# A change to a kernel

A Trainium2 kernel in Tile. Each change is traced through the code before it is run; then its result is given, and at the end why.

## The inputs

From the reference program:

~~~python
D_MODEL = 2048
BATCH = 1
SEQ = 256
DEPTH = 1
MEM_LEN = 256
D_MIX = 2 * D_MODEL
GM_WIDTH = D_MODEL // 2 * 2 // 2 * 2 // 2
GM_WIDTH = D_MIX // 2
GM_GROUPS = 4
GM_CHUNK = 128
SSM_WIDTH = D_MIX - GM_WIDTH
SSM_HEADDIM = 64
SSM_HEADS = SSM_WIDTH // SSM_HEADDIM
SSM_GROUPS = 8
SSM_STATE = 128
SSM_CONV = 4
SSM_CHUNK = 128
SSM_CONV_CH = SSM_WIDTH + 2 * SSM_GROUPS * SSM_STATE
IN_COLS = 2 * GM_WIDTH + SSM_WIDTH + SSM_CONV_CH + SSM_HEADS
XA_HEADS = 4
XA_HEADDIM = D_MODEL // XA_HEADS
D_FF = 5632
EPS = 1e-6
kernel_name = "hybrid_gmlp_ssd_macaron_memxattn"
_drawn_inputs = setup_inputs
def setup_inputs(seed: int = 0) -> dict:
    key = jax.random.key(seed)
    ks = jax.random.split(key, 32)
    f32 = jnp.float32
    def nrm(k, shape, scale):
        return jax.random.normal(k, shape, f32) * scale
    def gain(k, shape):
        return 1.0 + 0.1 * jax.random.normal(k, shape, f32)
    L = DEPTH
    dt0 = jnp.exp(jax.random.uniform(ks[12], (L, SSM_HEADS), f32) * (np.log(0.1) - np.log(0.001)) + np.log(0.001))
    dt_bias = dt0 + jnp.log(-jnp.expm1(-dt0))
    return {
        "x": nrm(ks[0], (BATCH, SEQ, D_MODEL), 1.0),
        "mem": nrm(ks[1], (BATCH, MEM_LEN, D_MODEL), 1.0),
        "ffn1_norm": gain(ks[2], (L, D_MODEL)),
        "ffn1_w_gu": nrm(ks[3], (L, D_MODEL, 2 * D_FF), D_MODEL ** -0.5),
        "ffn1_w_down": nrm(ks[4], (L, D_FF, D_MODEL), D_FF ** -0.5),
        "mix_norm": gain(ks[5], (L, D_MODEL)),
        "w_in": nrm(ks[6], (L, D_MODEL, IN_COLS), D_MODEL ** -0.5),
        "gm_v_norm": gain(ks[7], (L, GM_WIDTH)),
        "gm_w_s": nrm(ks[8], (L, GM_GROUPS, GM_CHUNK, GM_CHUNK), GM_CHUNK ** -0.5),
        "gm_b_s": gain(ks[9], (L, GM_GROUPS, GM_CHUNK)),
        "ssm_conv_w": nrm(ks[10], (L, SSM_CONV, SSM_CONV_CH), SSM_CONV ** -0.5),
        "ssm_conv_b": nrm(ks[11], (L, SSM_CONV_CH), 0.02),
        "ssm_dt_bias": dt_bias,
        "ssm_a_log": jnp.log(jax.random.uniform(ks[13], (L, SSM_HEADS), f32, 1.0, 16.0)),
        "ssm_d": gain(ks[14], (L, SSM_HEADS)),
        "ssm_norm": gain(ks[15], (L, SSM_WIDTH)),
        "w_out": nrm(ks[16], (L, D_MIX, D_MODEL), D_MIX ** -0.5),
        "xa_norm": gain(ks[17], (L, D_MODEL)),
        "mem_norm": gain(ks[18], (L, D_MODEL)),
        "xa_w_q": nrm(ks[19], (L, D_MODEL, D_MODEL), D_MODEL ** -0.5),
        "xa_w_kv": nrm(ks[20], (L, D_MODEL, 2 * D_MODEL), D_MODEL ** -0.5),
        "xa_w_o": nrm(ks[21], (L, D_MODEL, D_MODEL), D_MODEL ** -0.5),
        "ffn2_norm": gain(ks[22], (L, D_MODEL)),
        "ffn2_w_gu": nrm(ks[23], (L, D_MODEL, 2 * D_FF), D_MODEL ** -0.5),
        "ffn2_w_down": nrm(ks[24], (L, D_FF, D_MODEL), D_FF ** -0.5),
        "final_norm": gain(ks[25], (D_MODEL,)),
    }
def setup_inputs(seed=0):
    import zlib
    import numpy as np
    out = dict(_drawn_inputs(seed))
    spreads = {}
    factors = {'ssm_conv_b': 3.972, 'xa_norm': 7.312, 'mem_norm': 5.096, 'ffn2_norm': 6.719}
    for name, (base, spread) in spreads.items():
        noise = np.random.default_rng([zlib.crc32(name.encode()), seed]).standard_normal(out[name].shape)
        drawn = base * np.exp(spread * noise) if base else spread * noise
        out[name] = __import__('jax').numpy.asarray(drawn.astype(out[name].dtype))
    for name, factor in factors.items():
        out[name] = (out[name] * factor).astype(out[name].dtype)
    return out
~~~

## The kernel

This version passes the check below. Parts that the changes do not touch are left out, as marked.

~~~python
from contextlib import ExitStack
import concourse.bass as bass
import concourse.tile as tile
from concourse import mybir
from concourse.masks import make_identity
from concourse._compat import with_exitstack
F32 = mybir.dt.float32
F32R = mybir.dt.float32r
U16 = mybir.dt.uint16
AF = mybir.ActivationFunctionType
ALU = mybir.AluOpType
AX = mybir.AxisListType
PSUM = bass.MemoryType.PSUM
DRAM = bass.MemoryType.DRAM
P = 128
D = 2048
S = 256
NT = S // P
DFF = 5632
GM = 2048
SSM = 2048
HEADS = 32
HD = 64
GROUPS = 8
REP = HEADS // GROUPS
CONV = 4
XH = 4
XD = D // XH
EPS = 1e-6
BIG = 3.0e38
NC = 512
KG = 4
KP = 2
LOG1P_TERMS = 9
C_FFN1, C_MIX, C_SSM, C_XA, C_MEM, C_FFN2 = (16 * i for i in range(6))
C_CW = 96
C_CB = C_CW + 128
C_GB = C_CB + 32
N_COLS = C_GB + 4
@with_exitstack
def hybrid_layer(ctx: ExitStack, tc: tile.TileContext, x, xt, mem, memt, w_gu1, w_dn1, w_in, w_s, w_out,
                 w_q, w_kv, w_o, w_gu2, w_dn2, cols, rows, gm_vn, fin, out):
    nc = tc.nc
    const = ctx.enter_context(tc.tile_pool(name="const", bufs=1))
    wraw = ctx.enter_context(tc.tile_pool(name="wraw", bufs=3))
    whigh = ctx.enter_context(tc.tile_pool(name="whigh", bufs=3))
    wlow = ctx.enter_context(tc.tile_pool(name="wlow", bufs=2))
    wsum = ctx.enter_context(tc.tile_pool(name="wsum", bufs=1))
    wshigh = ctx.enter_context(tc.tile_pool(name="wshigh", bufs=1))
    wslow = ctx.enter_context(tc.tile_pool(name="wslow", bufs=1))
    big = ctx.enter_context(tc.tile_pool(name="big", bufs=12))
    tmp = ctx.enter_context(tc.tile_pool(name="tmp", bufs=6))
    small = ctx.enter_context(tc.tile_pool(name="small", bufs=2))
    mm = ctx.enter_context(tc.tile_pool(name="mm", bufs=8, space=PSUM))
    dram = ctx.enter_context(tc.tile_pool(name="dram", bufs=1, space=DRAM))
    steps, put_off = [0], []
    def pe(ins):
        return tc.keep_in_program_order(ins)
    def matmul(out, lhsT, rhs, start=False, stop=False):
        return pe(nc.tensor.matmul(out, lhsT=lhsT, rhs=rhs, start=start, stop=stop))
    def transpose(out, in_, identity):
        return pe(nc.tensor.transpose(out=out, in_=in_, identity=identity))
    def later(fn, by=1, bankless=False):
        put_off.append((steps[0] + by, len(put_off), fn, bankless))
    def step(shut=False, of=1):
        steps[0] += of
        for job in sorted(put_off, key=lambda j: j[:2]):
            if job[0] <= steps[0] and (job[3] or not shut):
                put_off.remove(job)
                job[2]()
    def slot(shape, dtype, name):
        return big.tile(shape, dtype, name=name, tag="slot")
    def half_k(dtype, name):
        return tmp.tile([P, NC], dtype, name=name, tag="t2k")
    def side(name):
        return mm.tile([P, NC], F32, name=name, tag="bank")
    h = [const.tile([P, NT, NC], F32, name=f"h{n}") for n in range(4)]
    x_v = x.rearrange("(t p) d -> p t d", p=P)
    def x_load(i, queue=nc.sync):
        c = i * KP * P
        queue.dma_start(out=h[c // NC][:, :, c % NC:c % NC + KP * P], in_=x_v[:, :, c:c + KP * P])
    def turned_load(w, i, queue, to=None):
        to = half_k(F32, "turned").rearrange("p (k s) -> p k s", k=KP) if to is None else to
        queue.dma_start(out=to, in_=w[i * KP * P:(i + 1) * KP * P, :].rearrange("(k p) s -> p k s", p=P))
        return to
    x_turned = {0: turned_load(xt, 0, nc.scalar)}
    col = const.tile([P, N_COLS], F32, name="col")
    nc.sync.dma_start(out=col[:, :C_MIX], in_=cols[:, :C_MIX])
    x_turned[2] = turned_load(xt, 2, nc.scalar)
    warm = const.tile([P, 1], F32, name="warm")
    nc.vector.memset(warm, 0.0)
    nc.scalar.activation(warm, warm, AF.Silu)
    rowb = const.tile([P, 3, HEADS], F32, name="rowb")
    ident = const.tile([P, P], F32, name="ident")
    make_identity(nc, ident)
    ones = const.tile([P, P], F32, name="ones")
    nc.gpsimd.memset(ones, 1.0)
    neghalf = const.tile([P, NT], F32, name="neghalf")
    nc.gpsimd.memset(neghalf, -0.5)
    pair = const.tile([2 * HEADS, HEADS], F32, name="pair")
    nc.gpsimd.tensor_tensor(out=pair, in0=ident[:2 * HEADS, :HEADS], in1=ident[:2 * HEADS, HEADS:2 * HEADS], op=ALU.add)
    PLAIN = {(0, 0): 0, (0, 1): 1, (1, 0): 2, (1, 1): 3}
    FOR_SUMS = {(0, 0): 0, (1, 0): 1, (1, 1): 2, (0, 1): 3}
    def load(w, r0, cs, at, fine=False):
        raw = wraw.tile([P, 2 * KP, NC], F32, name="raw")
# ... lines 106 to 123 left out
    def behind(instructions):
        order = ExitStack()
        for ins in instructions:
            order.enter_context(tc.issue_after(ins))
        return order
    last_cast = []
    def high(pool, x, n):
        t = pool.tile([P, 2 * KP, NC], F32R, name="hi")
        with behind(last_cast):
            last_cast[:] = [nc.scalar.copy(out=t[:, :n], in_=x[:, :n]).ins]
        return t
    last_split = []
    def split_op(**kw):
        with behind(last_split):
            last_split[:] = [nc.vector.tensor_tensor(**kw).ins]
    def low(pool, x, hi, n):
        t = pool.tile([P, 2 * KP, NC], F32R, name="lo")
        split_op(out=t[:, :n], in0=x[:, :n], in1=hi[:, :n].bitcast(F32), op=ALU.subtract)
        return t
    def split(raw, fine=False):
        if not fine:
            hi = high(whigh, raw, 2 * KP)
            return hi, low(wlow, raw, hi, 2 * KP)
        hi = whigh.tile([P, 2 * KP, NC], F32R, name="hi")
        lo = wlow.tile([P, 2 * KP, NC], F32R, name="lo")
        for b in range(2 * KP):
            nc.scalar.copy(out=hi[:, b], in_=raw[:, b])
            split_op(out=lo[:, b], in0=raw[:, b], in1=hi[:, b].bitcast(F32), op=ALU.subtract)
        return hi, lo
    def split_sums(raw):
        t = wsum.tile([P, 4, NC], F32, name="sum")
        split_op(out=t[:, 0:2], in0=raw[:, 0:3:2], in1=raw[:, 3:4].broadcast_to([P, 2, NC]), op=ALU.add)
        split_op(out=t[:, 2], in0=t[:, 0], in1=raw[:, 2], op=ALU.add)
        split_op(out=t[:, 3], in0=t[:, 2], in1=raw[:, 1], op=ALU.add)
        hi = high(whigh, raw, 3)
        lo = low(wlow, raw, hi, 3)
        thi = high(wshigh, t, 4)
        tlo = low(wslow, t, thi, 4)
        return [(hi[:, i], lo[:, i]) for i in range(3)] + [(thi[:, i], tlo[:, i]) for i in range(4)]
    ready = {}
    def proj_tok(w, r0, xts, cs, evac, kts=D // P):
        n = kts // KP
        ps = {}
        for i in range(n):
            hi, lo = split(load(w, r0 + i * KP * P, cs, PLAIN))
            order = [(t, k) for k in range(KP) for t in range(NT)]
            if i in (0, n - 1):
                order.sort()
            for t, k in order:
                if t not in ps:
                    ps[t] = [side("acc") for _ in range(2)]
                kt = i * KP + k
                xt = xts[kt // KG][:, kt % KG, :]
                xh, xl = xt[:, t * P:(t + 1) * P], xt[:, S + t * P:S + (t + 1) * P]
                first, last = kt == 0, kt == n * KP - 1
                for j in range(2):
                    matmul(ps[t][j], xh, hi[:, 2 * k + j], start=first)
                    matmul(ps[t][j], xh, lo[:, 2 * k + j])
                for j in range(2):
                    matmul(ps[t][j], xl, hi[:, 2 * k + j], stop=last)
                if last:
                    evac(t, ps[t])
            step()
    SOWN = {"m2": (2, 1), "m3": (7, 2), "m4": (3, 6)}
    SHARED = {"m1": (0, 0), "m6": (6, 5), "m5": (5, 3), "m7": (4, 4)}
    HOME = {(0, 0): "m2", (0, 1): "m3", (1, 0): "m4", (1, 1): "c11"}
    def tokens(x, k, t=None):
        f, n = (0, NT) if t is None else (t, 1)
        if len(x.shape) == 4:
            return tuple(x[:, i, 2 * k + f:2 * k + f + n].rearrange("p f s -> p (f s)") for i in range(2))
        return tuple(x[:, k, i * S + f * P:i * S + (f + n) * P] for i in range(2))
    def proj_sum(w, r0, xps, kinds, cs, mid, evac, order=None, fine=0, by_token=False):
# ... lines 196 to 200 left out
        def product(name, pairs, stop):
            start = name not in banks
            if start:
                banks[name] = side("acc")
            seq = [x for ah, al, bh, bl in pairs for x in ((ah, bh), (ah, bl), (al, bh))]
            for m, (a, b) in enumerate(seq):
                matmul(banks[name], a, b, start=start and m == 0, stop=stop and m == len(seq) - 1)
# ... lines 208 to 220 left out
        for m, i in enumerate(order):
# ... lines 222 to 241 left out
            else:
# ... lines 243 to 246 left out
                if m < fine:
                    turns = [((t, j), (k,)) for k in range(KP) for j in range(2) for t in range(NT)]
                for a, ((t, j), ks) in enumerate(turns):
                    name = HOME[t, j]
                    product(name, [(*tokens(x, k, t), hi[:, 2 * k + j], lo[:, 2 * k + j]) for k in ks],
                            m == (c_at[-1] if name == "c11" else n - 1))
                    if end and ks[-1] == KP - 1:
                        evac(t, j, banks[name])
                    if a == len(turns) // 2 - 1:
                        step(shut=s_at[0] <= m < s_at[-1], of=0.5)
                step(shut=s_at[0] - 1 < m < s_at[-1], of=0.5)
                continue
            step(shut=s_at[0] - 1 < m < s_at[-1])
    def proj_feat(w, xts, n0):
        ps = {}
        n = D // P // (2 * KP)
        for i in range(n):
            raw = wraw.tile([P, 2 * KP, NC], F32, name="raw")
            nc.sync.dma_start(out=raw, in_=w[2 * i * KP * P:2 * (i + 1) * KP * P, n0:n0 + NC].rearrange(
                "(k p) n -> p k n", p=P))
            hi, lo = split(raw)
            order = [(k, c) for k in range(2 * KP) for c in range(4)]
            if i in (0, n - 1):
                order.sort(key=lambda kc: kc[1])
            for a in range(0, len(order), 4):
                for w_part in (hi, lo):
                    for k, c in order[a:a + 4]:
                        kt = 2 * i * KP + k
                        if c not in ps:
                            ps[c] = side("acc")
                        xt = xts[kt // KG][:, kt % KG, :]
                        w_kc = w_part[:, k, c * P:(c + 1) * P]
                        if w_part is hi:
                            matmul(ps[c], w_kc, xt, start=kt == 0)
                        else:
                            matmul(ps[c][:, S:], w_kc, xt[:, :S], stop=kt == D // P - 1)
            step()
        return [ps[c] for c in range(4)]
    def sum_sq(ss, src):
        junk = half_k(F32, "junk")
        return nc.scalar.activation(junk, src, AF.Square, accum_out=ss)
    def rstd_of(ss, name):
        n = ss.shape[1]
        r = small.tile([P, n], F32, name=f"rstd_{name}", bufs=1)
        ms = small.tile([P, n], F32, name="ms")
        nc.vector.tensor_reduce(out=ms, in_=ss, axis=AX.X, op=ALU.add)
        nc.vector.tensor_scalar(out=ms, in0=ms, scalar1=1.0 / D, scalar2=EPS, op0=ALU.mult, op1=ALU.add)
        nc.gpsimd.tensor_tensor(out=r, in0=ms, in1=neghalf[:, :n], op=ALU.pow)
        return r
    def in_turn(src, last, op):
        if not src.tensor.name.startswith("turned"):
            return op()
        with behind(last):
            ins = op()
        last[:] = [ins.ins]
        return ins
    def to_operand(srcs, dst, q, c0=None, of=None):
        of = q if of is None else of
        if isinstance(srcs, list):
            ps = side("tpose").rearrange("p (k s) -> p k s", k=2)
            for k in range(2):
                for t in range(NT):
                    transpose(out=ps[:, k, t * P:(t + 1) * P],
                              in_=srcs[t][:, (of + k) * P:(of + k + 1) * P], identity=ident)
        else:
            ps = srcs
        if c0 is None:
            hi = in_turn(ps, last_cast, lambda: nc.scalar.copy(out=dst[:, q:q + 2, :S], in_=ps))
            lo = in_turn(ps, last_split, lambda: nc.vector.tensor_tensor(
                out=dst[:, q:q + 2, S:], in0=ps, in1=dst[:, q:q + 2, :S].bitcast(F32), op=ALU.subtract))
        else:
            scs = [col[:, c0 + of + k:c0 + of + k + 1] for k in range(2)]
            for k in range(2):
                hi = nc.scalar.activation(dst[:, q + k, :S], ps[:, k, :], AF.Copy, scale=scs[k])
            for k in range(2):
                lo = nc.vector.scalar_tensor_tensor(out=dst[:, q + k, S:], in0=ps[:, k, :], scalar=scs[k],
                                                    in1=dst[:, q + k, :S].bitcast(F32),
                                                    op0=ALU.mult, op1=ALU.subtract)
        return hi.ins, lo.ins
    def operand_later(srcs, to, name, c0=None, by=1):
        def half(q):
            if q == 0:
                to.append(slot([P, KG, 2 * S], F32R, name))
            return to_operand(srcs, to[at], q, c0)
        at = len(to) + sum(1 for o in owed if o is to)
        owed.append(to)
        def first():
            owed.remove(to)
            assert len(to) == at
            half(0)
            later(lambda: half(2), by=0)
        later(first, by)
    owed = []
    class Pieces(dict):
        def __init__(self, kinds, name, donor=None):
            self.kinds, self.name, self.half, self.made, self.donor = kinds, name, None, {}, donor
        def add(self, srcs, q, c0):
            return self.put(len(self), srcs, q, c0)
        def home(self, at):
            kind, donor = self.kinds[at], self.donor
            if self.half is None and donor is not None and len(donor) == len(donor.kinds):
                self.half, donor.half = donor.half, None
            if kind == "S":
                dst = slot([P, 2, 8, P], F32R, self.name + "s")
            elif self.half is None:
                two = slot([P, 2, KP, 2 * S], F32R, self.name)
                dst, self.half = two[:, 0], two[:, 1]
            else:
                dst, self.half = self.half, None
            self[at] = dst
            return dst
        def put(self, at, srcs, q, c0):
            dst = self.home(at)
            if self.kinds[at] == "C":
                self.made[at] = to_operand(srcs, dst, 0, c0, q)
                return
            if isinstance(srcs, list):
                ps = side("tpose").rearrange("p (f s) -> p f s", f=4)
                for f in range(4):
                    k, t = divmod(f, 2)
                    transpose(out=ps[:, f], in_=srcs[t][:, (q + k) * P:(q + k + 1) * P], identity=ident)
            else:
                ps = srcs.rearrange("p k (t s) -> p (k t) s", t=NT)
            self.made[at] = self.sums(dst, ps, None if c0 is None else c0 + q)
        def sums(self, dst, ps, c0=None):
            in_sbuf = ps.tensor.name.startswith("turned")
            if not in_sbuf or c0 is not None:
                a = half_k(F32, "forms").rearrange("p (f s) -> p f s", f=4)
            if in_sbuf and c0 is None:
                a = ps
            elif c0 is None:
                nc.scalar.copy(out=a, in_=ps)
            else:
                for k in range(2):
                    nc.scalar.activation(a[:, 2 * k:2 * k + 2], ps[:, 2 * k:2 * k + 2], AF.Copy,
                                         scale=col[:, c0 + k:c0 + k + 1])
            b = half_k(F32, "forms").rearrange("p (f s) -> p f s", f=4)
            in_turn(a, last_split, lambda: nc.vector.tensor_tensor(
                out=b[:, 0:2], in0=a[:, 1:2].broadcast_to([P, 2, P]), in1=a[:, 0:4:3], op=ALU.subtract))
            nc.vector.tensor_tensor(out=b[:, 2], in0=a[:, 0], in1=b[:, 1], op=ALU.subtract)
            nc.vector.tensor_tensor(out=b[:, 3], in0=a[:, 2], in1=b[:, 2], op=ALU.subtract)
            for x, f0, f1 in ((a, 0, 4), (b, 4, 8)):
                hi = in_turn(x, last_cast, lambda: nc.scalar.copy(out=dst[:, 0, f0:f1], in_=x))
                lo = nc.vector.tensor_tensor(out=dst[:, 1, f0:f1], in0=x, in1=dst[:, 0, f0:f1].bitcast(F32),
                                             op=ALU.subtract)
            return hi.ins, lo.ins
        def turn_later(self, srcs, by):
            planes = dram.tile([S, 2, NC], U16, name="planes", tag="planes", bufs=2)
            for t in range(NT):
                halves = tmp.tile([P, 2 * NC], U16, name="halves", tag="t2k")
                nc.scalar.copy(out=halves.rearrange("p (b n) -> p b n", b=2),
                               in_=srcs[t].bitcast(U16).rearrange("p (n b) -> p b n", b=2))
                nc.gpsimd.dma_start(out=planes[t * P:(t + 1) * P].rearrange("p b n -> p (b n)"), in_=halves)
            for q in (0, 2):
                def fetch(q=q):
                    to = half_k(F32, "turned").rearrange("p (k s) -> p k s", k=KP)
                    nc.sync.dma_start(out=to.bitcast(U16).rearrange("p k s -> p (k s)").rearrange("p (k s) -> p k s", k=KP),
                                      in_=planes[:, :, q * P:(q + 2) * P].rearrange("s b n -> (s b) n"), transpose=True)
                    later(lambda: self.put(len(self), to, 0, None), by=by[1], bankless=True)
                later(fetch, by=by[0] + q / 4, bankless=True)
        def later(self, srcs, c0=None, by=1):
            for q in (0, 2):
                later(lambda q=q: self.add(srcs, q, c0), by)
    class Normed:
        def __init__(self, name, c0, kinds=None, bys=None, stats_by=3):
            self.bys, self.stats_by = bys, stats_by
            self.name, self.c0 = name, c0
            self.xts = [] if kinds is None else Pieces(kinds, f"xp_{name}")
            self.ss = small.tile([P, NT, 4], F32, name=f"ss_{name}", bufs=1)
        def chunk(self, n, by=1):
            srcs = [h[n][:, t, :] for t in range(NT)]
            if isinstance(self.xts, Pieces):
                for i in (2 * n, 2 * n + 1):
                    later(lambda i=i: self.xts.put(i, srcs, i % 2 * KP, self.c0 + n * KG),
                          self.bys.get(i, by))
                later(lambda: self.stats(n), self.stats_by)
            else:
                operand_later(srcs, self.xts, f"xt_{self.name}{n}", self.c0 + n * KG, by)
                self.stats(n)
        def stats(self, n):
            for t in range(NT):
                sum_sq(self.ss[:, t, n:n + 1], h[n][:, t, :])
            if n == 3:
                self.rstd = rstd_of(self.ss, self.name)
    def axpy(y, a, x):
        return nc.vector.scalar_tensor_tensor(out=y, in0=x, scalar=a, in1=y, op0=ALU.mult, op1=ALU.add)
    def parts_of(banks):
        m1, m6, m5, m7 = banks
        a, z, y, y2 = (half_k(F32, "part") for _ in range(4))
        nc.scalar.copy(out=a, in_=m1)
        total(z, m6, a, ALU.subtract)
        total(y, m5, z)
        total(z, m7, z)
        total(y2, m7, y)
        return a, y, z, y2
    def add_sum(w, r0, xps, kinds, order, scale, done=None, each=None, by_token=False):
        for n in (0, 2):
            def mid(banks):
                m1, m6, m5, m7 = banks
                a, v, y = (half_k(F32, "part") for _ in range(3))
                nc.scalar.copy(out=a, in_=m1)
                total(v, m6, a, ALU.subtract)
                axpy(h[n][:, 0, :], scale, a)
                total(y, m5, v)
                total(v, m7, v)
                axpy(h[n + 1][:, 0, :], scale, y)
                total(y, m7, y)
                axpy(h[n][:, 1, :], -scale, v)
                axpy(h[n + 1][:, 1, :], scale, y)
            def evac(t, j, ps):
                ins = axpy(h[n + j][:, t, :], scale, ps)
                if each is not None:
                    each(n + j, t, ins)
            proj_sum(w, r0, xps, kinds[n // 2], (n * NC, (n + 1) * NC), mid, evac, order,
                     by_token=by_token and n == 2)
            if done is not None:
                done(n)
                done(n + 1)
    def total(out, a, b, op=ALU.add):
        nc.vector.tensor_tensor(out=out, in0=a, in1=b, op=op)
    GU_KINDS, GU_ORDER = "CSCSCSCC", [0, 2, 1, 4, 3, 6, 5, 7]
    FIRST_KINDS, FIRST = "CCCCCSCC", [0, 2, 4, 6, 1, 3, 5, 7]
    DN_KINDS = {5: ("CCSCSCSCCC", None), 6: ("CCCCSCCSCCSS", [0, 1, 4, 2, 7, 3, 5, 10, 6, 11, 8, 9])}
# ... lines 470 to 476 left out
                def mid(banks):
                    m["m1"], m["y"], m["z"], m["y2"] = parts_of(banks)
                def evac(t, j, ps):
                    g, u = (m["z"], m["y2"]) if t else (m["m1"], m["y"])
                    if j == 0:
                        total(g, ps, g, ALU.subtract if t else ALU.add)
                        nc.scalar.activation(g, g, AF.Silu, scale=nrm.rstd[:, t:t + 1])
                        return
                    total(u, ps, u)
                    nc.vector.scalar_tensor_tensor(out=g, in0=u, scalar=nrm.rstd[:, t:t + 1], in1=g,
                                                   op0=ALU.mult, op1=ALU.mult)
                    gs.append(g)
# ... lines 489 to 496 left out
    BYS = {4: 1, 6: 1.5, 5: 2.5, 7: 3}
    n1 = Normed("ffn1", C_FFN1, GU_KINDS)
    def first_load(i, fine=False):
        ready[id(w_gu1), 0, i, (0, DFF)] = load(w_gu1, i * KP * P, (0, DFF), PLAIN, fine)
# ... lines 501 to 504 left out
    def x_operand(i, then=None):
        n1.xts.put(i, x_turned.pop(i), i % 2 * KP, n1.c0 + i // 2 * KG)
        if then is not None:
            x_turned[then] = turned_load(xt, then, nc.sync)
    idle = const.tile([P, S], F32, name="idle")
    nc.vector.memset(idle, 0.0)
    def keep_busy(n):
        ps = side("idle")
        for i in range(n):
            matmul(ps[:, :S], idle[:, :P], idle, start=True, stop=True)
    keep_busy(5)
    x_operand(0)
    for i, then, by in ((2, 6, 0.5), (4, 1, 1), (6, 3, 2), (1, 5, 3), (3, 7, 4), (5, None, 5), (7, None, 6)):
        later(lambda i=i, then=then: x_operand(i, then), by=by)
    for i in range(8):
        later(lambda i=i: x_load(i), by=2.5 + i / 2)
    for n in range(4):
        later(lambda n=n: n1.stats(n), by=5.5 + n / 2)
    def late_loads():
        with behind(n1.xts.made[7]):
            nc.vector.memset(col[:, C_MIX:], 0.0)
            nc.vector.memset(rowb, 0.0)
        nc.gpsimd.dma_start(out=col[:, C_MIX:], in_=cols[:, C_MIX:])
        nc.gpsimd.dma_start(out=rowb, in_=rows.rearrange("(o r) h -> o r h", o=1).broadcast_to([P, 3, HEADS]))
    later(late_loads, by=12)
    nx = Normed("mix", C_MIX)
    ffn(n1, w_gu1, w_dn1, nx.chunk, fine=2)
    misc = wsum.tile([P, 4, NC], F32, name="sum").rearrange("p a n -> p (a n)")
# ... lines 533 to 535 left out
    misc2 = wshigh.tile([P, 4, NC], F32, name="hi").rearrange("p a n -> p (a n)")
# ... lines 537 to 544 left out
    def spread_rstd():
        rb_ps = side("rb")
        for t in range(NT):
            diag = half_k(F32, "diag")
            nc.vector.tensor_scalar(out=diag[:, :P], in0=ident, scalar1=rstd[:, t:t + 1], scalar2=None, op0=ALU.mult)
            matmul(rb_ps[:, t * P:(t + 1) * P], ones, diag[:, :P], start=True, stop=True)
        nc.scalar.copy(out=rstd_b, in_=rb_ps[:, :S])
    later(spread_rstd, by=3)
    PAD = CONV - 1
# ... lines 554 to 557 left out
    def gather(ps):
        xis = []
        for q in range(2):
            low_terms = half_k(F32, "lows").rearrange("p (c s) -> p c s", c=2)
            for i in range(2):
                xi = xin[turn[0] % len(xin)]
                turn[0] += 1
                nc.scalar.copy(out=low_terms[:, i], in_=ps[2 * q + i][:, S:])
                nc.vector.tensor_tensor(out=xi[:, PAD:], in0=ps[2 * q + i][:, :S], in1=low_terms[:, i], op=ALU.add)
                xis.append(xi)
        return xis
    def conv_silu(xi, ct, out_):
        nc.vector.tensor_tensor(out=xi[:, PAD:], in0=xi[:, PAD:], in1=rstd_b, op=ALU.mult)
        acc = half_k(F32, "cacc")[:, :S]
        for k in range(CONV):
            wk = col[:, C_CW + k * 32 + ct:C_CW + k * 32 + ct + 1]
            if k == 0:
                nc.scalar.activation(acc, xi[:, :S], AF.Copy, scale=wk)
            else:
                nc.vector.scalar_tensor_tensor(out=acc, in0=xi[:, k:k + S], scalar=wk, in1=acc,
                                               op0=ALU.mult, op1=ALU.add)
        nc.scalar.activation(out_, acc, AF.Silu, bias=col[:, C_CB + ct:C_CB + ct + 1])
    raw_dt = wraw.tile([P, KG, NC], F32, name="raw")
    raw_dt = raw_dt[:, 0, :].rearrange("p (k h) -> p k h", h=HEADS)
    nc.sync.dma_start(out=raw_dt, in_=w_in[:, DT0:DT0 + HEADS].rearrange("(k p) h -> p k h", p=P))
    def raw_dts():
        wd = whigh.tile([P, 2 * KP, NC], F32R, name="hi").rearrange("p a n -> p (a n)")[:, :2 * NC]
        wd = wd.rearrange("p (k h) -> p k h", h=2 * HEADS)
        nc.scalar.copy(out=wd[:, :, :HEADS], in_=raw_dt)
        nc.vector.tensor_tensor(out=wd[:, :, HEADS:], in0=raw_dt, in1=wd[:, :, :HEADS].bitcast(F32), op=ALU.subtract)
        pdt = side("dt")
        for k in range(D // P):
            matmul(pdt[:2 * HEADS, :], wd[:, k, :], nx.xts[k // KG][:, k % KG, :],
                   start=(k == 0), stop=(k == D // P - 1))
        dtf = half_k(F32, "dtf")
        nc.scalar.copy(out=dtf[:2 * HEADS, :], in_=pdt[:2 * HEADS, :])
        later(lambda: make_dt(dtf))
    def make_dt(dtf):
# ... lines 596 to 603 left out
        sp = [small.tile([P, NT, HEADS], F32, name=f"sp{i}", bufs=1) for i in range(3)]
        ex = small.tile([P, NT + 1, HEADS], F32, name="ex", bufs=1)
# ... lines 606 to 608 left out
        nc.scalar.activation(ex, ex, AF.Exp, scale=-1.0)
# ... lines 610 to 626 left out
    dt = small.tile([P, NT, HEADS], F32, name="dt", bufs=1)
    cum = small.tile([P, NT, HEADS], F32, name="cum", bufs=1)
    ecum = small.tile([P, HEADS], F32, name="ecum", bufs=1)
    cum_rows = dram.tile([NT, HEADS * P], F32, name="cum_rows")
    def make_cum(dta):
        cts = []
        for t in range(NT):
            cps = side("cps")
            matmul(cps[:HEADS, :P], dta[:, t, :], upper, start=True, stop=True)
            ct = half_k(F32, "cumt")
            nc.scalar.copy(out=ct[:HEADS, :P], in_=cps[:HEADS, :P])
            nc.gpsimd.dma_start(out=cum_rows[t].rearrange("(h l) -> h l", h=HEADS), in_=ct[:HEADS, :P])
            cts.append(ct)
        later(lambda: cum_tokens(cts))
    def cum_tokens(cts):
        for t in range(NT):
            cps = side("cps")
            transpose(out=cps[:, :HEADS], in_=cts[t][:HEADS, :P], identity=ident[:HEADS, :HEADS])
            nc.vector.tensor_copy(out=cum[:, t, :], in_=cps[:, :HEADS])
        nc.scalar.activation(ecum, cum[:, 1, :], AF.Exp)
    bt = slot([P, GROUPS, S], F32, "bt")
    ctr = slot([P, GROUPS, S], F32, "ct")
    def b_tokens(q):
        ps = side("tpose")
        for i in range(4):
            transpose(out=ps[:, i * P:(i + 1) * P], in_=bt[:, q * 4 + i, :P], identity=ident)
        nc.any.tensor_copy(out=btok[:, q * 4:q * 4 + 4, :], in_=ps.rearrange("p (g n) -> p g n", n=P))
# ... lines 654 to 657 left out
        dst = bt if c < 2 else ctr
# ... lines 659 to 663 left out
    def x_tokens(c, i0, xf):
        tps = side("tpose").rearrange("p (t k s) -> p t k s", t=NT, k=2)
        for t in range(NT):
            for i in range(2):
                transpose(out=tps[:, t, i, :], in_=xf[:, i, t * P:(t + 1) * P], identity=ident)
        for t in range(NT):
            h0 = (c * 4 + i0) * 2
            nc.any.tensor_copy(out=y[t][:, h0:h0 + 4, :],
                               in_=tps[:, t].rearrange("p k (h d) -> p (k h) d", d=HD))
# ... lines 673 to 679 left out
    def per_head(ap, n):
        return ap.unsqueeze(2).broadcast_to([P, ap.shape[1], n])
    dend = small.tile([P, HEADS], F32, name="dend", bufs=1)
    scan = {}
    def scan_start(t, j):
        if j == 0:
            scan["xdt"] = scan[f"xdt{t}"] = xdt = slot([P, HEADS, HD], F32, "xdt")
            nc.vector.tensor_tensor(out=xdt, in0=y[t], in1=per_head(dt[:, t, :], HD), op=ALU.mult)
            nc.vector.tensor_tensor(out=y[t], in0=y[t], in1=per_head(rowb[:, 2, :], HD), op=ALU.mult)
        dec = slot([P, 16, P], F32, "dec")
        nc.gpsimd.dma_start(
            out=dec.rearrange("p h l -> p (h l)"),
            in_=cum_rows[t:t + 1, j * 16 * P:(j + 1) * 16 * P].broadcast_to([P, 16 * P]))
        later(lambda: scan_decay(t, j, dec), by=1.5)
# ... lines 694 to 734 left out
    def scan_states():
        scan["states"] = states = wslow.tile([P, GROUPS, REP * HD], F32, name="lo")
        xdt = scan["xdt0"]
        for q in range(4):
            st = side("st").rearrange("p (g d) -> p g d", g=2)
            for i in range(2):
                g = q * 2 + i
                matmul(st[:, i, :], btok[:, g, :], xdt[:, g * REP:(g + 1) * REP, :], start=True, stop=True)
            nc.any.tensor_copy(out=states[:, q * 2:q * 2 + 2, :], in_=st)
    nc.gpsimd.dma_start(out=wst, in_=w_s.rearrange("g s t -> s g t"))
    nc.gpsimd.affine_select(out=wst, in_=wst, pattern=[[0, 4], [1, P]], compare_op=ALU.is_ge, fill=0.0,
                            base=0, channel_multiplier=-1)
    v = [slot([P, 4, NC], F32, f"v{t}") for t in range(NT)]
    ss_v = small.tile([P, NT, 4], F32, name="ss_v", bufs=1)
    for i, (by, to) in enumerate(((3, 8), (8, 12), (14, 18.5), (18.5, 23))):
        later(lambda i=i: scan_start(i // 2, i % 2), by=by)
        later(lambda i=i: scan_apply(i // 2, i % 2), by=to)
    for c in (0, 2):
        def evac(t, ps):
            for j in range(2):
                nc.scalar.activation(v[t][:, c + j, :], ps[j], AF.Gelu_apprx_tanh, scale=rstd[:, t:t + 1])
                sum_sq(ss_v[:, t, c + j:c + j + 1], v[t][:, c + j, :])
        proj_tok(w_in, 0, nx.xts, (V0 + c * NC, V0 + (c + 1) * NC), evac)
    wss = []
    def mixed_weights():
        rstd_v = rstd_of(ss_v, "v")
        for t in range(NT):
            w1 = half_k(F32, "wss").rearrange("p (g t) -> p g t", g=4)
            nc.vector.tensor_scalar(out=w1, in0=wst, scalar1=rstd_v[:, t:t + 1], scalar2=None, op0=ALU.mult)
            wss.append(w1)
    def make_mixed(g):
        wn = half_k(F32, "wn")
        nc.gpsimd.dma_start(out=wn, in_=gm_vn[:, g * NC:(g + 1) * NC].broadcast_to([P, NC]))
        for t in range(NT):
            mx = side("mixed")
            matmul(mx, wss[t][:, g, :], v[t][:, g, :], start=True, stop=True)
            nc.vector.tensor_tensor(out=v[t][:, g, :], in0=mx, in1=wn, op=ALU.mult)
    mixed_weights()
    for g in range(4):
        later(lambda g=g: make_mixed(g), by=2 + g)
    OUT_KINDS = "CCCCSCSC", "SCSCSCSC"
    ats = Pieces(OUT_KINDS[0], "at")
    for c in (0, 2):
        gss = [[], []]
        def evac(t, ps):
            for j in range(2):
                g = half_k(F32, "gate")
                nc.scalar.activation(g, ps[j], AF.Gelu_apprx_tanh, scale=rstd[:, t:t + 1])
                nc.vector.scalar_tensor_tensor(out=g, in0=v[t][:, c + j, :],
                                               scalar=col[:, C_GB + c + j:C_GB + c + j + 1],
                                               in1=g, op0=ALU.add, op1=ALU.mult)
                gss[j].append(g)
        proj_tok(w_in, 0, nx.xts, (U0 + c * NC, U0 + (c + 1) * NC), evac)
        for j in range(2):
            ats.later(gss[j], by=1 + j)
    ss_m = small.tile([P, NT, 4], F32, name="ss_m", bufs=1)
    for c in (0, 2):
        def evac(t, ps):
            for j in range(2):
                g = half_k(F32, "gate")
                nc.scalar.activation(g, ps[j], AF.Silu, scale=rstd[:, t:t + 1])
                ys = y[t][:, (c + j) * 8:(c + j + 1) * 8, :].rearrange("p h d -> p (h d)")
                nc.vector.tensor_tensor(out=ys, in0=ys, in1=g, op=ALU.mult)
                sum_sq(ss_m[:, t, c + j:c + j + 1], ys)
        proj_tok(w_in, 0, nx.xts, (Z0 + c * NC, Z0 + (c + 1) * NC), evac)
    rstd_m = rstd_of(ss_m, "m")
    mts = Pieces(OUT_KINDS[1], "mt")
    def m_operand(c):
        gs = []
        for t in range(NT):
            ys = y[t][:, c * 8:c * 8 + 8, :].rearrange("p h d -> p (h d)")
            nc.vector.tensor_scalar(out=ys, in0=ys, scalar1=rstd_m[:, t:t + 1], scalar2=None, op0=ALU.mult)
            gs.append(ys)
        mts.later(gs, C_SSM + c * KG)
    for c in range(4):
        later(lambda c=c: m_operand(c), by=1 + c)
    XA_KINDS = "CCCCCSCS"
    na = Normed("xa", C_XA, XA_KINDS, {4: 1, 6: 1, 5: 1.5, 7: 2}, 8)
    class Both:
        made = {}
        def __getitem__(self, i):
            return ats[i] if i < 8 else mts[i - 8]
    add_sum(w_out, 0, Both(), ("CCCCCCSC" + OUT_KINDS[1], OUT_KINDS[0] + OUT_KINDS[1]), None, 1.0, na.chunk)
    def split_to(dst, src):
        nc.scalar.copy(out=dst[:, :, :S], in_=src)
        nc.vector.tensor_tensor(out=dst[:, :, S:], in0=src, in1=dst[:, :, :S].bitcast(F32), op=ALU.subtract)
    def prep_mem():
        ss_mem = small.tile([P, NT, 4], F32, name="ss_mem", bufs=1)
        for t in range(NT):
            m_t = slot([P, 4, NC], F32, f"mem{t}")
            nc.gpsimd.dma_start(out=m_t.rearrange("p c n -> p (c n)"), in_=mem[t * P:(t + 1) * P, :])
            for c in range(4):
                nc.scalar.activation(m_t[:, c, :], m_t[:, c, :], AF.Square, accum_out=ss_mem[:, t, c:c + 1])
        turned = []
        for half in range(2):
            two = slot([P, 4, KP, S], F32, "memturned")
            for i in range(4):
                turned_load(memt, half * 4 + i, nc.gpsimd, two[:, i])
                turned.append(two[:, i])
        return turned, rstd_of(ss_mem, "mem")
    def heads(w, xps, kinds, order, c, take):
        parts = {}
        def mid(banks):
            parts.update(enumerate(parts_of(banks)))
        def evac(t, j, ps):
            x = parts[2 * t + j]
            total(x, ps, x, ALU.subtract if (t, j) == (1, 0) else ALU.add)
            take(j, t, x)
        proj_sum(w, 0, xps, kinds, (c, c + XD), mid, evac, order)
    MEM_KINDS = "CCCCCCSS"
    XA_ORDER, MEM_ORDER = [0, 1, 2, 5, 3, 7, 4, 6], [0, 1, 2, 6, 3, 7, 4, 5]
    qts, kts, mem_ts = [], [], Pieces(MEM_KINDS, "memt")
    def by_head(to, name, scale=None):
        got = {}
        def take(j, t, x):
            got[j, t] = x
            if scale is not None:
                nc.scalar.mul(x, x, scale[:, t:t + 1])
            if t == 1:
                operand_later([got[j, 0], got[j, 1]], to, name, by=1 + j / 2)
        return take
    for hd in (0, 2):
# ... lines 857 to 859 left out
        for at, by in (((0, 2), (1, 2), (2, 6), (3, 6.5), (4, 7), (5, 7.5)), ((6, 1), (7, 2)))[hd // 2]:
            later(lambda at=at: mem_ts.put(at, mem_turned[at], at % 2 * KP, C_MEM + at // 2 * KG), by=by)
    lscale = small.tile([P, NT], F32, name="lscale", bufs=1)
    nc.gpsimd.tensor_scalar(out=lscale, in0=na.rstd, scalar1=float(XD) ** -0.5, scalar2=None, op0=ALU.mult)
    pts = []
    def attend(hd, kt):
# ... lines 866 to 872 left out
        mx = small.tile([P, NT], F32, name="mx")
# ... lines 874 to 876 left out
        sm = small.tile([P, NT], F32, name="sm")
# ... lines 878 to 884 left out
    def turn_probs(hd, pr):
        tps = side("tpose").rearrange("p (m s) -> p m s", m=2)
        for m in range(2):
            for t in range(NT):
                transpose(out=tps[:, m, t * P:(t + 1) * P], in_=pr[:, t, m * P:(m + 1) * P], identity=ident)
        if hd % 2 == 0:
            pts.append(slot([P, 2, 2, 2 * S], F32R, "pts"))
        split_to(pts[hd // 2][:, hd % 2], tps)
# ... lines 893 to 896 left out
    O_KINDS = "CCCSCSCC"
# ... lines 898 to 907 left out
        at = len(ots)
        dst = ots.home(at)
# ... lines 910 to 915 left out
        def take(j, m, x):
            nc.scalar.mul(vvs[j][:, m, 0, :], x, rstd_mem[:, m:m + 1])
            nc.vector.scalar_tensor_tensor(out=vvs[j][:, m, 1, :], in0=x, scalar=rstd_mem[:, m:m + 1],
                                           in1=vvs[j][:, m, 0, :].bitcast(F32), op0=ALU.mult, op1=ALU.subtract)
# ... lines 920 to 925 left out
    ss_f = small.tile([P, NT, 4], F32, name="ss_f", bufs=1)
    o_v = out.rearrange("(t p) d -> p t d", p=P)
    fws, pre = {}, {}
    def finish(n, t, added):
# ... lines 930 to 935 left out
        if n == 2:
            pre[t] = small.tile([P, 1], F32, name=f"pre{t}", bufs=1)
# ... lines 938 to 941 left out
        r = small.tile([P, 1], F32, name=f"rstd_f{t}", bufs=1)
        ms = small.tile([P, 1], F32, name="ms")
# ... lines 944 to 957 left out
def kernel(**inputs):
# ... lines 959 to 962 left out
    def per_partition(v):
        return np.ascontiguousarray(v.reshape(-1, P).T)
# ... lines 965 to 976 left out
    args = {k: nc.dram_tensor(f"in_{k}", v.shape, mybir.dt.from_np(v.dtype), kind="ExternalInput").ap()
            for k, v in arrays.items()}
    out = nc.dram_tensor("out_0", (S, D), F32, kind="ExternalOutput").ap()
# ... lines 980 to 984 left out
~~~

## The check

Each version is built for the chip and then run in the instruction-level simulator with its race detector on. The run must end, and the outputs must be finite and agree with the reference within bounds. A version can fail by a data race, a semaphore race, a deadlock, NaN or inf, wrong values, a read of memory that it has not written, or a refusal by the build. The simulator fills memory that was never written with NaN and refuses most reads of bytes that still belong to an earlier tile. Tile gives a tile its slot at its first write; tiles of one tag take their slots in the order in which the code first writes them, while other ready work may be reordered; a deadlock over slots is found when the kernel is built.

## Change 1, to the kernel above

~~~diff
--- before.py
+++ after.py
@@ -293,8 +293,26 @@
         nc.vector.tensor_scalar(out=ms, in0=ms, scalar1=1.0 / D, scalar2=EPS, op0=ALU.mult, op1=ALU.add)
         nc.gpsimd.tensor_tensor(out=r, in0=ms, in1=neghalf[:, :n], op=ALU.pow)
         return r
-    def in_turn(src, last, op):
-        if not src.tensor.name.startswith("turned"):
+    def write_planes(srcs, n=NC):
+        planes = dram.tile([len(srcs) * P, 2, n], U16, name="planes", tag="planes", bufs=4)
+        for t, src in enumerate(srcs):
+            halves = tmp.tile([P, 2 * n], U16, name="halves", tag="t2k")
+            nc.scalar.copy(out=halves.rearrange("p (b n) -> p b n", b=2),
+                           in_=src.bitcast(U16).rearrange("p (n b) -> p b n", b=2))
+            nc.gpsimd.dma_start(out=planes[t * P:(t + 1) * P].rearrange("p b n -> p (b n)"), in_=halves)
+        return planes
+    def read_turned(to, planes, c0, n):
+        nc.sync.dma_start(out=to, in_=planes[:, :, c0:c0 + n].rearrange("s b n -> (s b) n"), transpose=True)
+    def turn_over(srcs, by, put):
+        planes = write_planes(srcs)
+        def fetch(q):
+            to = half_k(F32, "turned")
+            read_turned(to.bitcast(U16).rearrange("p (k s) -> p k s", k=KP), planes, q * P, KP * P)
+            later(lambda: put(to.rearrange("p (k s) -> p k s", k=KP), q), by=by[1], bankless=True)
+        for q in (0, 2):
+            later(lambda q=q: fetch(q), by=by[0] + q / 4, bankless=True)
+    def in_turn(src, last, op, c0=None):
+        if not src.tensor.name.startswith("turned") or c0 is not None and c0 < C_MIX:
             return op()
         with behind(last):
             ins = op()
@@ -317,11 +335,12 @@
         else:
             scs = [col[:, c0 + of + k:c0 + of + k + 1] for k in range(2)]
             for k in range(2):
-                hi = nc.scalar.activation(dst[:, q + k, :S], ps[:, k, :], AF.Copy, scale=scs[k])
+                hi = in_turn(ps, last_cast, lambda k=k: nc.scalar.activation(
+                    dst[:, q + k, :S], ps[:, k, :], AF.Copy, scale=scs[k]), c0)
             for k in range(2):
-                lo = nc.vector.scalar_tensor_tensor(out=dst[:, q + k, S:], in0=ps[:, k, :], scalar=scs[k],
-                                                    in1=dst[:, q + k, :S].bitcast(F32),
-                                                    op0=ALU.mult, op1=ALU.subtract)
+                lo = in_turn(ps, last_split, lambda k=k: nc.vector.scalar_tensor_tensor(
+                    out=dst[:, q + k, S:], in0=ps[:, k, :], scalar=scs[k], in1=dst[:, q + k, :S].bitcast(F32),
+                    op0=ALU.mult, op1=ALU.subtract), c0)
         return hi.ins, lo.ins
     def operand_later(srcs, to, name, c0=None, by=1):
         def half(q):
@@ -336,10 +355,21 @@
             half(0)
             later(lambda: half(2), by=0)
         later(first, by)
+    def operand_turned(srcs, to, name, c0=None, by=(1, 4)):
+        at = len(to) + sum(1 for o in owed if o is to)
+        owed.append(to)
+        def put(src, q):
+            if q == 0:
+                owed.remove(to)
+                assert len(to) == at
+                to.append(slot([P, KG, 2 * S], F32R, name))
+            to_operand(src, to[at], q, c0)
+        turn_over(srcs, by, put)
     owed = []
     class Pieces(dict):
         def __init__(self, kinds, name, donor=None):
             self.kinds, self.name, self.half, self.made, self.donor = kinds, name, None, {}, donor
+            self.due = 0
         def add(self, srcs, q, c0):
             return self.put(len(self), srcs, q, c0)
         def home(self, at):
@@ -378,11 +408,11 @@
                 nc.scalar.copy(out=a, in_=ps)
             else:
                 for k in range(2):
-                    nc.scalar.activation(a[:, 2 * k:2 * k + 2], ps[:, 2 * k:2 * k + 2], AF.Copy,
-                                         scale=col[:, c0 + k:c0 + k + 1])
+                    in_turn(ps, last_cast, lambda k=k: nc.scalar.activation(
+                        a[:, 2 * k:2 * k + 2], ps[:, 2 * k:2 * k + 2], AF.Copy, scale=col[:, c0 + k:c0 + k + 1]), c0)
             b = half_k(F32, "forms").rearrange("p (f s) -> p f s", f=4)
-            in_turn(a, last_split, lambda: nc.vector.tensor_tensor(
-                out=b[:, 0:2], in0=a[:, 1:2].broadcast_to([P, 2, P]), in1=a[:, 0:4:3], op=ALU.subtract))
+            in_turn(ps, last_split, lambda: nc.vector.tensor_tensor(
+                out=b[:, 0:2], in0=a[:, 1:2].broadcast_to([P, 2, P]), in1=a[:, 0:4:3], op=ALU.subtract), c0)
             nc.vector.tensor_tensor(out=b[:, 2], in0=a[:, 0], in1=b[:, 1], op=ALU.subtract)
             nc.vector.tensor_tensor(out=b[:, 3], in0=a[:, 2], in1=b[:, 2], op=ALU.subtract)
             for x, f0, f1 in ((a, 0, 4), (b, 4, 8)):
@@ -390,20 +420,11 @@
                 lo = nc.vector.tensor_tensor(out=dst[:, 1, f0:f1], in0=x, in1=dst[:, 0, f0:f1].bitcast(F32),
                                              op=ALU.subtract)
             return hi.ins, lo.ins
-        def turn_later(self, srcs, by):
-            planes = dram.tile([S, 2, NC], U16, name="planes", tag="planes", bufs=2)
-            for t in range(NT):
-                halves = tmp.tile([P, 2 * NC], U16, name="halves", tag="t2k")
-                nc.scalar.copy(out=halves.rearrange("p (b n) -> p b n", b=2),
-                               in_=srcs[t].bitcast(U16).rearrange("p (n b) -> p b n", b=2))
-                nc.gpsimd.dma_start(out=planes[t * P:(t + 1) * P].rearrange("p b n -> p (b n)"), in_=halves)
-            for q in (0, 2):
-                def fetch(q=q):
-                    to = half_k(F32, "turned").rearrange("p (k s) -> p k s", k=KP)
-                    nc.sync.dma_start(out=to.bitcast(U16).rearrange("p k s -> p (k s)").rearrange("p (k s) -> p k s", k=KP),
-                                      in_=planes[:, :, q * P:(q + 2) * P].rearrange("s b n -> (s b) n"), transpose=True)
-                    later(lambda: self.put(len(self), to, 0, None), by=by[1], bankless=True)
-                later(fetch, by=by[0] + q / 4, bankless=True)
+        def turn_later(self, srcs, by, c0=None, at=None):
+            if at is None:
+                at = self.due
+                self.due += 2
+            turn_over(srcs, by, lambda to, q: self.put(at + q // 2, to, q, c0))
         def later(self, srcs, c0=None, by=1):
             for q in (0, 2):
                 later(lambda q=q: self.add(srcs, q, c0), by)
@@ -415,7 +436,14 @@
             self.ss = small.tile([P, NT, 4], F32, name=f"ss_{name}", bufs=1)
         def chunk(self, n, by=1):
             srcs = [h[n][:, t, :] for t in range(NT)]
-            if isinstance(self.xts, Pieces):
+            turned = n < 2
+            if turned and isinstance(self.xts, Pieces):
+                self.xts.turn_later(srcs, (1 + n / 2, 4 + n), self.c0 + n * KG, 2 * n)
+                later(lambda: self.stats(n), self.stats_by)
+            elif turned:
+                operand_turned(srcs, self.xts, f"xt_{self.name}{n}", self.c0 + n * KG, (1 + n / 2, 4 + n))
+                self.stats(n)
+            elif isinstance(self.xts, Pieces):
                 for i in (2 * n, 2 * n + 1):
                     later(lambda i=i: self.xts.put(i, srcs, i % 2 * KP, self.c0 + n * KG),
                           self.bys.get(i, by))
@@ -786,7 +814,7 @@
                 gss[j].append(g)
         proj_tok(w_in, 0, nx.xts, (U0 + c * NC, U0 + (c + 1) * NC), evac)
         for j in range(2):
-            ats.later(gss[j], by=1 + j)
+            ats.turn_later(gss[j], (1 + j, 4))
     ss_m = small.tile([P, NT, 4], F32, name="ss_m", bufs=1)
     for c in (0, 2):
         def evac(t, ps):
@@ -805,7 +833,7 @@
             ys = y[t][:, c * 8:c * 8 + 8, :].rearrange("p h d -> p (h d)")
             nc.vector.tensor_scalar(out=ys, in0=ys, scalar1=rstd_m[:, t:t + 1], scalar2=None, op0=ALU.mult)
             gs.append(ys)
-        mts.later(gs, C_SSM + c * KG)
+        mts.turn_later(gs, (1, 4), C_SSM + c * KG)
     for c in range(4):
         later(lambda c=c: m_operand(c), by=1 + c)
     XA_KINDS = "CCCCCSCS"
~~~

### Trace

**Step 1. The diff, in order.**
- `write_planes`: DRAM tag `planes`, now `bufs=4`, shape [256, 2, 512] U16. Two `halves` tiles per call in tag `t2k`.
- `read_turned`: transposing DMA on `nc.sync`.
- `turn_over`: two fetches, each into a `turned` tile of `t2k`, with the put `by[1]` steps later.
- `in_turn` gains `c0` and skips ordering for `c0 < C_MIX`.
- `to_operand` passes its scaled casts and splits through `in_turn` with `c0`, and `sums` its scaled activations into `a` and its first subtraction into `b`.
- `operand_turned`: new, for list operands in tag `slot`.
- `Pieces.due` and `turn_later(c0, at)`: piece numbers fixed at the call.
- `Normed.chunk`: chunks 0 and 1 are turned by DMA.
- `ats` uses `turn_later(gss[j], (1 + j, 4))`. `mts` uses `turn_later(gs, (1, 4), C_SSM + c * KG)`.

**Step 2. Shapes of the turn.** `to.bitcast(U16)` is [P, 1024], viewed as [P, 2, 512]. The source is `planes[:, :, c0:c0 + 256]` as [(s b) = 512, 256]. Transposed, 256 columns fill two groups of 128 partitions, and each row holds 512 halfwords, which are 256 interleaved fp32 values. The dtype has 2 bytes, the queue is SP and the destination is SBUF, as the Trainium skill's DMA page requires. The sources (`h[n][:, t, :]`, gates, `ys`) are fp32 [P, 512], so `halves` matches. Closed by the shapes.

**Step 3. Are the scale columns right?** For a C piece, `put` calls `to_operand(srcs, dst, 0, c0, q)`, so `of = q` and the columns are `c0 + q + k`. For an S piece, `c0 + q` goes to `sums`. With q = 0 or 2 these are the columns the old path used. In `operand_turned`, q serves both dst and column. No fault.

**Step 4. Does the `in_turn` change touch the first loads?** `x_turned` tiles are named `turned`, with c0 from 0 to 15, below 16, so they still run `op()` directly. `memturned` does not begin with `turned`. With `c0=None`, `a = ps` for turned tiles, so testing `ps` is the same. Closed.

**Step 5. List order for `nx`.** Chunk 0 fetches at +1 and +1.5, with puts at 5 and 5.5. Chunk 1 fetches at +1.5 and +2, with puts at 6.5 and 7. The down pass opens with C pieces, which step by 0.5 twice, so q = 0 precedes q = 2 and `assert len(to) == at` holds. The pass has 10 or 12 pieces, so both are done before `chunk(2)`. Four `turned` tiles are held at most. `mid` in `add_sum` adds `a` and `v`, and `a` has its last reader, `axpy(h[n][:, 0, :], scale, a)`, before `y` is first written. Six slots suffice.

**Step 6. `ats`.** After a U pass the fetches for j = 0 fall at +1 and at +2 (1.5 rounded up to a whole step), and for j = 1 at +2 and +3. The puts come at +5, +6, +6 and +7. At most four `turned` tiles are held, and the next gates are written in trip i = 7, after step 7. `due` gives 0, 2, 4, 6. The first four pieces are C and take no `t2k` tile. For the second U pass, piece 4 is S with `c0=None`, so `a = ps` and only `b` is needed: 4 + 1 tiles. Closed.

**Step 7. `mts`: how many `turned` tiles are alive at once?** `later(lambda c=c: m_operand(c), by=1 + c)` runs m_operand at 1, 2, 3, 4 from the end of the Z passes. The `w_out` pass starts with six C pieces, so time moves by 0.5. The lines computing `s_at` are left out, but the first S in `"CCCCCCSC"` is number 6, and the printed `shut` tests suggest no holding back before it. Fetches fall at `1 + c + 1 + q/4`:

| c | fetches | puts |
|---|---|---|
| 0 | 2, 2.5 | 6, 6.5 |
| 1 | 3, 3.5 | 7, 7.5 |
| 2 | 4, 4.5 | 8, 8.5 |
| 3 | 5, 5.5 | 9, 9.5 |

Eight fetches precede the first put in the code. With whole steps the fetch due at 5.5 still sorts before the put due at 6. Tag `t2k` has `bufs=6`.

**Step 8. Does this only delay?** The `halves` tiles are transient: `planes` has four slots, and a ScalarE copy and a DMA release each one. The first six `turned` tiles take all six slots and have no reader until their puts. The seventh, first written by the fetch at 5, needs a release. The oldest can be released only by the put at 6.

**Step 9. The put at 6.** It is `mts` piece 0, kind `OUT_KINDS[1][0] = "S"`, with `c0 = C_SSM`. In `sums`, `if not in_sbuf or c0 is not None` creates `a = half_k(F32, "forms")`, again tag `t2k`. The readers of the turned tile are the activations that write `a`. Tiles of one tag are first written in code order, so `a` comes after turned tiles seven and eight. The cycle is:
- tile seven waits for a slot among tiles one to six;
- tile one waits for its reader, the activation into `a`;
- `a` waits for its slot behind tiles seven and eight.

**Step 10. Can another held tile be freed first?** Tile two goes to piece 1, kind C, which needs no `t2k` tile. Its cast, however, goes through `in_turn(ps, last_cast, ...)` and so is queued behind piece 0's activations, which were recorded in `last_cast`. It cannot run either. Tile three goes to an S piece and needs a `forms` tile, and later ones sit in the same chains. Nothing outside the put jobs reads a turned tile. Reordering does not help, since both first-write order and the edges are fixed.

**Step 11. Remaining places.** `na` turns chunks 0 and 1 during the 16-piece second `w_out` pass: four held tiles and C kinds only, so it fits. The turned `ffn2` chunks also stay at four if their call resembles the others; those lines are left out. The `slot` tag sees its puts later and `y` read earlier, which eases it.

**Step 12. Weighing.** One fault stands: eight `turned` tiles are asked for in a six-slot tag before the first consumer, and that consumer itself needs a later tile of the tag. It does not depend on timing. The forecast is a slot deadlock found while the kernel is built.

Verdict before the run: it deadlocks (chance of passing: 5 in 100).

### Result

The version deadlocked.

~~~text
DeadlockException: Deadlock detected!
Tile turned_9060 (needed by I-9061, InstDmaTransposeAnt from kernel.py::305) is waiting for a slot of tag 't2k' of pool 'tmp' (bufs=6); all of that tag's slots are held by turned_8940, turned_8960, turned_8983, turned_9003, turned_9026, turned_9046.
Tile raw_9264 (needed by I-9265, InstDMACopy from kernel.py::108) is waiting for a slot of tag 'raw' (without tag= or offset=, a tile's tag is its name) of pool 'wraw' (bufs=3); all of that tag's slots are held by raw_9106, raw_9164, raw_9210.
If the tiles on a line above must be live at the same time, raise bufs= for their tag or give some of them another tag.
  line 1008, in kernel: with tile.TileContext(nc) as tc:
~~~

## Trying a fix

Step 7 found this, with steps 8 to 10 closing the cycle: turned_9060 is its seventh fetch, and turned_8940 to turned_9046 are the six waiting tiles in `t2k` (`bufs=6`). The raw_9264 line likely follows from it. The `mts` puts must come sooner after their fetches.

~~~diff
--- before.py
+++ after.py
@@ -834,5 +834,5 @@
             nc.vector.tensor_scalar(out=ys, in0=ys, scalar1=rstd_m[:, t:t + 1], scalar2=None, op0=ALU.mult)
             gs.append(ys)
-        mts.turn_later(gs, (1, 4), C_SSM + c * KG)
+        mts.turn_later(gs, (1, 1.5), C_SSM + c * KG)
     for c in range(4):
         later(lambda c=c: m_operand(c), by=1 + c)
~~~

Fetches at 2, 2.5, 3 and on now have puts at 3.5, 4, 4.5 and on. At most four `turned` tiles should be live, and an S piece adds `a`, then `b` once its turned tile is read, so six slots suffice. The puts still come later than in the passing kernel, so tag `slot` should hold. The risk is the `turned` tiles of `na` and of the left-out second feed-forward call, which this fault hid. Chance of passing: 77 in 100.

The patched version passed the check.

The run confirms that shortening the wait from 4 to 1.5 steps clears the slot deadlock and that the left-out second feed-forward call hid no failure; it was not run on a chip. The count of at most four turned tiles assumes half steps. The printed `of=0.5` calls give them, but the lines that decide which trips take that branch are left out. The patch cures the fault. All turned operands stay, but each `mts` transposing DMA has less room before its consumer.

## Why change 1 failed

The deciding rule is that tiles of one tag are first written in code order; it is part of the stated check. The slot count comes from the code and the message. Before the change, `mts.later` transposed each piece on TensorE into a PSUM bank inside the put itself, so no `t2k` tile waited there for a later job, and `forms` tiles were used up within one put.

On a chip. The build stops while the instructions are being ordered, so no program exists and nothing reaches a chip.

The trace in hindsight. Steps 7 to 10 decided it and hold; the recounted times agree with the code. Step 7 leaned on the left-out lines that compute `s_at`; the message settles that no put released a slot before the seventh fetch. Step 11 left the `ffn2` call open because its lines are left out; the failing build did not settle that, since it stopped earlier, but the patched version passed with that call unchanged.

To carry over. When a change moves loads ahead of their consumers through a delayed job list, tabulate every fetch and put time across overlapping calls, and count the tiles held plus the temporaries the first consumer takes from the same tag. Where that exceeds `bufs`, go through the tag's first writes in code order and, at each that finds all slots held, check that some held tile can be released without that tile or a later tile of the tag; if one can each time, the change only waits, and if at one of them none can, it deadlocks.
